# A change to a kernel

A Trainium2 kernel in raw Bass. Each change is traced through the code before it is run; then its result is given, and at the end why.

## The inputs

From the reference program:

~~~python
D_MODEL = 1024
BATCH = 1
SEQ = 512
DEPTH = 4
DEC_BATCH = 8
DEC_SEQ = 8
PAST_LEN = 1024
PAGE_SIZE = 128
N_MIXERS = 3
N_GMLP_LAYERS = (DEPTH + 2) // 3
N_CONV_LAYERS = (DEPTH + 1) // 3
N_MLA_LAYERS = DEPTH // 3
ALPHA = (2.0 * DEPTH) ** 0.25
BETA = (8.0 * DEPTH) ** -0.25
LN_EPS = 1e-5
RMS_EPS = 1e-6
GMLP_DIM = 2 * D_MODEL
GMLP_GROUPS = 8
GMLP_CHUNK = 128
CONV_WIDTH = 31
MLA_HEADS = 8
MLA_Q_RANK = 384
MLA_KV_RANK = 256
MLA_NOPE = 128
MLA_ROPE = 64
MLA_V = 128
ROPE_THETA = 10000.0
Q_BLOCK = 128
MLA_SCALE = (MLA_NOPE + MLA_ROPE) ** -0.5
FFN_DIM = ((8 * D_MODEL + 3 * 256 - 1) // (3 * 256)) * 256
kernel_name = 'hybrid_gmlp_conformer_mla_adaln_deepnorm_step'
~~~

The reference program's inputs, by name, type and shape:

~~~text
x_prompt: float32 [1, 512, 1024]
x_sample: float32 [8, 8, 1024]
cache_ckv: float32 [1, 80, 128, 256]
cache_krope: float32 [1, 80, 128, 64]
state_conv: float32 [1, 8, 30, 1024]
page_table: int32 [8, 8]
c_prompt: float32 [1, 1024]
c_sample: float32 [8, 1024]
ada_w: float32 [4, 1024, 6144]
ada_b: float32 [4, 6144]
ln_mix_g: float32 [4, 1024]
ln_mix_b: float32 [4, 1024]
ln_ffn_g: float32 [4, 1024]
ln_ffn_b: float32 [4, 1024]
ffn_w_gate: float32 [4, 1024, 2816]
ffn_w_up: float32 [4, 1024, 2816]
ffn_w_down: float32 [4, 2816, 1024]
gmlp_w_in: float32 [2, 1024, 4096]
gmlp_ln_g: float32 [2, 2048]
gmlp_ln_b: float32 [2, 2048]
gmlp_w_s: float32 [2, 8, 128, 128]
gmlp_b_s: float32 [2, 8, 128]
gmlp_w_out: float32 [2, 2048, 1024]
conv_w_pw1: float32 [1, 1024, 2048]
conv_b_pw1: float32 [1, 2048]
conv_w_dw: float32 [1, 31, 1024]
conv_b_dw: float32 [1, 1024]
conv_ln_g: float32 [1, 1024]
conv_ln_b: float32 [1, 1024]
conv_w_pw2: float32 [1, 1024, 1024]
conv_b_pw2: float32 [1, 1024]
mla_w_down: float32 [1, 1024, 704]
mla_g_q: float32 [1, 384]
mla_g_kv: float32 [1, 256]
mla_w_uq: float32 [1, 384, 1536]
mla_w_uk: float32 [1, 256, 8, 128]
mla_w_uv: float32 [1, 256, 8, 128]
mla_w_o: float32 [1, 1024, 1024]
~~~

## The kernel

This version passes the check below. Parts that the changes do not touch are left out, as marked.

~~~python
from contextlib import ExitStack
import numpy as np
import concourse.bass as bass
from concourse import mybir
F32 = mybir.dt.float32
F32R = mybir.dt.float32r
I32 = mybir.dt.int32
ACT = mybir.ActivationFunctionType
ALU = mybir.AluOpType
AX = mybir.AxisListType
P = 128
D = 1024
KT = D // P
SEQ = 512
DEC_B, DEC_T = 8, 8
NS = DEC_B * DEC_T
TOK = SEQ + NS
HALF = TOK // 2
HP = SEQ - HALF
TT = 5
DEPTH = 4
NC = 1 + DEC_B
# ... lines 23 to 29 left out
HEADS, NOPE, ROPE, VD = 8, 128, 64, 128
QR, KVR = 384, 256
DOWN = QR + KVR + ROPE
# ... lines 33 to 40 left out
SLOTS, BANKS = 5, 4
# ... lines 42 to 50 left out
RING_T = 4
SCORE_BANKS = (4, 5, 2, 3)
# ... lines 53 to 58 left out
    def up(self, k=1):
        self.n += k
        return self.n
# ... lines 62 to 67 left out
def trunk(nc, A, O):
    ctx = ExitStack()
    with ctx:
        def sem(name):
            return ctx.enter_context(nc.semaphore(name))
        top = [-(-nc.sbuf_base // 64) * 64]
        def at(name, shape, dt, offset):
            return nc.alloc_sbuf_tensor_at(name, shape, dt, offset=offset)
# ... lines 76 to 96 left out
        ident = sb("ident", [P, P])
# ... lines 98 to 109 left out
        epsl = sb("epsl", [P, 2])
# ... lines 111 to 115 left out
        HB = 2 * KT * TOK * 4
        h_at = region(HB)
# ... lines 118 to 122 left out
        LNB = 4 * TOK * 8
# ... lines 124 to 136 left out
        s_at = top[0]
# ... lines 138 to 171 left out
        ca = Place(a_at, HB, "conv-act")
        wd_in = ca("wd_in", [CW, D])
        prod_at = ca.at
        st_in = ca("st_in", [4 * CTX, 2, D])
        prods = (at("prod0", [P, DEC_B, DEC_T, CW], F32, prod_at), ca("prod1", [P, DEC_B, DEC_T, CW]))
        diag = ca("diag", [P, 2, PE_TAPS, P])
        sp3 = Place(s_at, SB, "mla")
        qn = sp3("qn", [P, HEADS, TOK])
        kn_at = sp3.at
# ... lines 181 to 186 stand in the diff
        mk = Place(kn_at, size([P, HEADS, SEQ]), "mla-kn")
        pgrT = mk("pgrT", [P, PAST])
        scx = mk("scx", [P, KVR])
        ctxs = mk("ctxs", [P, 2, HEADS, NS])
        ml = Place(ln_at, LNB, "mla-ln")
        ckv = ml("ckv", [P, TT, KVR])
        ckvT = ml("ckvT", [P, 2, TOK])
        krT = ml("krT", [P, TOK])
        kr2 = ml("kr2", [P, TT, 2, ROPE])
        qrs = ml("qrs", [P, DEC_B // 2, HEADS, DEC_T])
        smask = ml("smask", [P, DEC_B // 2, P])
        att = ml("att", [P, 4, 8])
        satt = ml("satt", [P, 8])
# ... lines 200 to 206 stand in the diff
        pg_a = ms("pg_a", [P, 2, PAGES, KVR])
        pt_at = ms.at
        uv = at("uv", [P, 2, D], F32, pt_at)
        pgT = ms("pgT", [P, 2, 2, PAST])
        pgrs = [ms("pgr0", [P, PAGES, 2, ROPE])]
        mp_ = Place(pt_at, 16384, "mla-h3")
        pexp = mp_("pexp", [P, 4, 512])
        pT = mp_("pT", [P, 2, 4, P])
        ma = Place(a_at, HB, "mla-act")
        dtok = ma("dtok", [P, TT, DOWN])
        qrt = ma("qrt", [P, TT, HEADS * ROPE])
        ukr = ma("ukr", [P, 2, D])
        rtab = ma("rtab", [P, TT, ROPE])
        gqk = ma("gqk", [P, QR + KVR])
        ssq = ma("ssq", [P, TT, 2])
        mb = Place(a_at, HB, "mla-act2")
        pg_b = mb("pg_b", [P, 2, PAGES, KVR])
        pgrs.append(mb("pgr1", [P, PAGES, 2, ROPE]))
        cmask = mb("cmask", [P, P])
        vtok = at("vtok", [P, 4, D], F32, w_hi_at)
        pg_c = at("pg_c", [P, 2, PAGES, KVR], F32, w_hi_at)
        pgrs.append(at("pgr2", [P, PAGES, 2, ROPE], F32, w_hi_at + size([P, 2, PAGES, KVR])))
        pgs = (pg_a, pg_b, pg_c)
        yo = at("yo", [P, 2, D], F32, s_at)
        ada_w1 = at("ada_w1", [P, ADA1, 2048], F32, s_at)
        assert s_at + ADA1 * 2048 * 4 <= hf_at
        pb = ctx.enter_context(nc.psum_tensor("pb", [P, 8, 512], F32))
# ... lines 234 to 243 left out
        acc_free = sem("acc_free")
        aux_ready = sem("aux_ready")
        aux_free = sem("aux_free")
# ... lines 247 to 279 left out
        diag_free = sem("diag_free")
        diag_ready = sem("diag_ready")
        st_ready = sem("st_ready")
        d_ready = sem("d_ready")
        ssq_ready = sem("ssq_ready")
# ... lines 285 to 290 stand in the diff
        qr_ready = sem("qr_ready")
        sc_ready = sem("sc_ready")
        nm_ready = sem("nm_ready")
        sc_free = sem("sc_free")
        p_ready = sem("p_ready")
# ... lines 296 to 298 left out
        pt_in = sem("pt_in")
# ... lines 300 to 302 left out
        uv_full = sem("uv_full")
# ... lines 304 to 306 left out
        def one(t, m, cols=slice(None)):
# ... lines 308 to 320 left out
        DCH = ((0, 256), (256, 256), (512, 192))
# ... lines 322 to 334 left out
        plan = Plan()
# ... lines 336 to 407 left out
        def plan_ffn(l):
# ... lines 409 to 427 left out
            plan.mark[l, "end"] = len(plan.srcs)
        for l in range(DEPTH):
            (plan_gmlp, plan_conv, plan_mla)[l % 3](l)
            plan.mark[l, "mix"] = len(plan.srcs)
            plan_ffn(l)
        N_UNITS = len(plan.srcs)
        landed = []
        for u in range(N_UNITS):
            landed.append(16 * len(plan.srcs[u]) + (landed[u - SLOTS] if u >= SLOTS else 0))
# ... lines 437 to 442 stand in the diff
                for blk in range(2):
                    for tt in tts:
                        yield blk, tt
            for blk in range(2, n_blocks):
                for tt in range(TT):
                    yield blk, tt
        @block.sync
        def _(sp):
# ... lines 451 to 460 left out
            for name in ("conv_b_pw1", "conv_b_dw", "conv_ln_g", "conv_ln_b", "conv_b_pw2", "c_prompt", "c_sample"):
                src = A[name].rearrange("l (m c) -> (l m) c", c=P)
# ... lines 463 to 466 left out
            for dst, src in loads:
                sp.dma_start(dst, src).then_inc(const_in, 16)
            U = Tally()
            def load_to(end):
                while U.n < end:
                    u = U.n
                    s = u % SLOTS
                    if u >= SLOTS:
                        sp.wait_ge(acc_ready, plan.freed[u - SLOTS])
                    at_ = 0
                    for src in plan.srcs[u]:
                        words = src.shape[1] * src.shape[2]
                        sp.dma_start(w_raw[:, s, at_:at_ + words].rearrange("p (k n) -> p k n", k=src.shape[1]), src
                                     ).then_inc(raw_full[s], 16)
                        at_ += words
                    U.up()
            AP = Tally()
            def ada_to(l, end):
                while AP.n < min(ADA_PAIRS * (l + 1), ADA_PAIRS * l + end):
# ... lines 486 to 488 left out
                    if p >= n:
                        sp.wait_ge(ada_used, AP.n - n + 1)
# ... lines 491 to 493 left out
            def ffn(l):
                if l + 1 < DEPTH:
                    load_to(plan.mark[l, "mix"])
                    if l == 1:
                        sp.wait_ge(out_done, OUTS * 16)
# ... lines 499 to 509 left out
            for l in range(DEPTH):
                j, t = l // 3, 2 * l
                if l % 3 == 0:
# ... lines 513 to 516 left out
                    sp.wait_ge(h_ready, 4 * t + 4)
                    for ph in range(2):
                        for g in range(4 * ph, 4 * ph + 4):
                            load_to(plan.mark[l, 0, 8] + 4 if g == 4 else plan.mark[l, ph, min(2 * (g % 4) + 3, 8)])
                            sp.wait_ge(a_ready, 8 + a_n.n - 4)
                            for n, name in enumerate(("gmlp_ln_g", "gmlp_ln_b")):
                                sp.dma_start(gbt[:, g % 2, n, :], A[name][j, g * 256:(g + 1) * 256]
                                             .partition_broadcast(P)).then_inc(gb_full[g % 2], 16)
                            sp.dma_start(bsb[:, g % 2, :], A["gmlp_b_s"][j, g:g + 1, :]
                                         .broadcast_to([P, P])).then_inc(gb_full[g % 2], 16)
                            a_n.up(4)
                elif l % 3 == 1:
# ... lines 529 to 535 stand in the diff
                    sp.wait_ge(pt_in, 16)
                    sp.wait_ge(sc_ready, 1)
                    sp.dma_start(cmask[:], A["c_causal"]).then_inc(mask_in, 16)
                    pairs = A["c_smask"].rearrange("r (p b) c -> b r p c", b=2)
                    for b in range(2):
                        sp.dma_start(smask[R * b:R * (b + 1)], pairs[b]).then_inc(mask_in, 16)
                    for p in range(DEC_B // 2):
                        if p == 2:
                            sp.wait_ge(acc_ready, plan.mark[l, "contexts"])
                        if p >= 3:
                            load_to(plan.mark[l, "q"] + SLOTS)
                            sp.wait_ge(pg_used, p - 2)
                        for b in range(2):
                            for g in range(PAGES):
                                n = (2 * p + b) * PAGES + g
                                page = sp.value_load(pt_sb[0:1, n:n + 1], min_val=0,
                                                     max_val=A["cache_ckv"].shape[1] - 1)
                                sp.dma_start(pgs[p % 3][:, b, g, :].unsqueeze(1), A["cache_ckv"][j, bass.ds(page, 1)]
# ... lines 554 to 556 left out
                    sp.wait_ge(nm_ready, 4 * HEADS + DEC_B // 2)
                    sp.dma_start(uv[:], A["mla_w_uv"][j].rearrange("(c p) h v -> p c (h v)", p=P)
                                 ).then_inc(uv_full, 16)
# ... lines 560 to 562 left out
            for tt in range(TT):
                sp.wait_ge(yo_ready, tt + 1)
                dst = (O["y_prompt"][0, tt * P:(tt + 1) * P, :] if tt < 4
                       else O["y_sample"].rearrange("b t d -> (b t) d"))
                sp.dma_start(dst, yo[0:dst.shape[0], tt % 2, :]).then_inc(y_out[tt % 2], 16)
            sp.wait_ge(y_out[0], 48)
            sp.wait_ge(y_out[1], 32)
            sp.wait_ge(out_done, OUTS * 16)
            for n in range(2):
                sp.wait_ge(vo_done[n], VOUTS * 16 + 16)
            sp.wait_ge(kv_out, 64)
        @block.gpsimd
        def _(pool):
            DG = Tally()
            def split_to(end):
                while U.n < end:
# ... lines 579 to 583 left out
                    nc.gpsimd.tensor_tensor(w_lo[:, s, 0:w], w_raw[:, s, 0:w], w_hi[:, s, 0:w].bitcast(F32),
                                            ALU.subtract).then_inc(split_full, 1)
                    U.up()
            U = Tally()
            def conv(l):
                for m in range(KT):
# ... lines 590 to 593 left out
                    nc.gpsimd.tensor_tensor(
                        diag[:, m % 2], ident[:].unsqueeze(1).to_broadcast([P, PE_TAPS, P]),
                        one(wdT, m, slice(0, PE_TAPS)).unsqueeze(2).to_broadcast([P, PE_TAPS, P]),
                        ALU.mult).then_inc(diag_ready, 1)
# ... lines 598 to 602 left out
                    nc.gpsimd.tensor_tensor(prods[m % 2][:], win, one(wdT, m).unsqueeze(1).unsqueeze(1)
                                            .to_broadcast([P, DEC_B, DEC_T, CW]), ALU.mult).then_inc(prod_ready, 1)
# ... lines 605 to 633 left out
        def _(pe):
            pe.sem_inc(diag_free, 2)
            U, G, X, AR, PR, AT, AB = [Tally() for _ in range(7)]
# ... lines 637 to 668 left out
            def aux_bank():
                pe.wait_ge(aux_free, X.n + 1)
                return BANKS + X.n % BANKS
            def product(out, ks, w_at, m_hi, m_lo, w_moves=False):
                n = len(ks)
                for q, k in enumerate(ks):
                    s, cols = w_at(k)
# ... lines 676 to 698 left out
            def transposes(parts):
                b = aux_bank()
                for n, (c0, src) in enumerate(parts):
                    rows, cols = src.shape
                    last = nc.tensor.transpose(pb[0:cols, b, c0:c0 + rows], src, ident[0:rows, 0:rows])
                last.then_inc(aux_ready, 1)
                X.up()
# ... lines 706 to 725 left out
            def two_banks(t, h):
                banks = []
# ... lines 728 to 732 left out
            def second_stats():
                mean_p, sq_p = two_banks(NT.n, 1)
                cols = half_cols(1)
# ... lines 736 to 780 left out
            def conv_stats(h):
                mean_p, sq_p = two_banks("conv", h)
                cols = half_cols(h)
# ... lines 784 to 790 left out
            def down_norm(kt, turn=False, by_half=False, late=0, between=None):
# ... lines 792 to 815 left out
                cols = half_cols(0)
# ... lines 817 to 852 left out
            for tt in range(TT):
                rows = P if tt < 4 else NS
# ... lines 855 to 949 left out
            def tok_major(chunk, tt, kts, hi, lo):
                slots, slot_of, n = chunk
                b = acc_bank()
                product(pb[:, b, 0:n], range(kts),
                        lambda k: (slots[slot_of(k)[0]], slice(slot_of(k)[1] * n, (slot_of(k)[1] + 1) * n)),
                        lambda k: hi[:, k, token_tile(tt)], lambda k: lo[:, k, token_tile(tt)],
                        w_moves=True).then_inc(acc_ready, 1)
                G.up()
            def mla(l):
                t = 2 * l
# ... lines 960 to 983 stand in the diff
                    for tt in range(TT):
                        tok_major((slots, lambda k: (0, k), 256), tt, 3, ql_hi, ql_lo)
                def absorb(h):
                    pe.wait_ge(acc_free, BANKS + nope_done[h])
                    b = acc_bank()
                    for c in range(2):
                        last = mm(pb[:, b, c * NS:(c + 1) * NS], ukT[:, h, c * P:(c + 1) * P], qn[:, h, SEQ:],
                                  True, True)
# ... lines 992 to 1003 stand in the diff
                    for hf_ in range(2):
                        half_product(s, 3, hf_, (ql_hi, ql_lo))
# ... lines 1006 to 1023 stand in the diff
                        pe.wait_ge(sc_free, 2 * i - 2)
                    qb = 2 * i // HEADS
                    N, q = (qb + 1) * P, slice(qb * P, (qb + 1) * P)
                    for n in (2 * i, 2 * i + 1):
                        mm(pb[:, SCORE_BANKS[n % 4], 0:N], qn[:, n % HEADS, q], kn[:, n % HEADS, 0:N], True, False)
                    for n in (2 * i, 2 * i + 1):
                        r = slice(n % 2 * ROPE, (n % 2 + 1) * ROPE)
                        mm(pb[:, SCORE_BANKS[n % 4], 0:N], qrT[r, n % HEADS // 2, q], krT[r, 0:N], False, True
                           ).then_inc(sc_ready, 1)
# ... lines 1033 to 1040 left out
                def contexts(n):
                    qb, h = divmod(n, HEADS)
                    pe.wait_ge(pt_copied, n + 1)
                    pe.wait_ge(acc_free, G.n + BANKS - 1)
                    for kb in range(qb + 1):
                        last = mm(pb[:, n % 2, 0:P], vtok[:, kb, h * P:(h + 1) * P], pT[:, n % 2, kb, :],
                                  kb == 0, kb == qb)
                    last.then_inc(acc_ready, 1)
# ... lines 1049 to 1055 stand in the diff
                    if i + 2 < NA // 2:
                        scores(i + 2)
                    for n in (2 * i, 2 * i + 1):
                        contexts(n)
                pe.wait_ge(sc_free, NA)
                pe.wait_ge(pt_copied, NA)
                pe.wait_ge(acc_free, G.n + BANKS)
# ... lines 1063 to 1082 left out
                def sample_scores(p):
                    pe.wait_ge(acc_free, G.n + BANKS)
                    score_banks[p] = []
                    for q in range(3):
# ... lines 1087 to 1094 left out
                        for n in range(2):
                            rows = slice(ROPE * n, ROPE * (n + 1))
# ... lines 1097 to 1105 left out
                for p in range(PAIRS):
# ... lines 1107 to 1109 left out
                    if p:
                        pe.wait_ge(aux_free, context)
                        turn_context()
                    pe.wait_ge(aux_free, X.n + BANKS - (1 if p else 0))
# ... lines 1114 to 1116 left out
                    pe.wait_ge(aux_free, X.n + BANKS)
# ... lines 1118 to 1153 left out
            for tt in range(TT):
                pe.wait_ge(xa_ready, 16 * 2 * DEPTH + (8 if tt < 2 else 16))
                cols = slice(tt * P, min((tt + 1) * P, TOK))
# ... lines 1157 to 1164 left out
        def _(act):
            fn = nc.scalar.activation
# ... lines 1167 to 1187 left out
            def apply(t, early, loads=None):
                for h in range(2):
# ... lines 1190 to 1194 left out
                    for g in range(2):
# ... lines 1196 to 1198 left out
                        for i in range(4):
# ... lines 1200 to 1202 left out
                            for dst in (hf[:, g, i, 0:w], h_hi[:, m, h * HALF:h * HALF + w]):
                                last = fn(dst, xa[:, m, h * HALF:h * HALF + w], ACT.Identity,
                                          scale=cs[:, t % RING_T, m, 0:1], bias=cb[:, t % RING_T, m, 0:1])
# ... lines 1206 to 1212 left out
            def residuals(t):
                act.wait_ge(h_ready, 4 * (t + 1))
                for h in range(2):
                    for m in range(KT):
                        fn(xa[:, m, half_cols(h)], xa[:, m, half_cols(h)], ACT.Identity,
                           scale=ag[:, t, m:m + 1], bias=ab[:, t, m:m + 1]).then_inc(xa_ready, 1)
            def final():
                t = 2 * DEPTH
                for h in range(2):
                    deviation(t, h)
                    for m in range(KT):
                        if m % 2 == 0:
                            act.wait_ge(n_ready, 8 * t + 4 * h + m // 2 + 1)
                        fn(xa[:, m, half_cols(h)], xa[:, m, half_cols(h)], ACT.Identity,
                           scale=ag[:, t, m:m + 1], bias=ab[:, t, m:m + 1]).then_inc(xa_ready, 1)
# ... lines 1228 to 1258 left out
            def gmlp(l):
# ... lines 1260 to 1273 left out
                def normalise_v(g):
# ... lines 1275 to 1279 left out
                    for tt in range(TT):
                        last = fn(vn[:, g % 2, tt, :], v_sb[:, tt, g * 256:(g + 1) * 256], ACT.Identity,
                                  scale=vrs[:, tt:tt + 1], bias=vnb[:, tt:tt + 1])
                    last.then_inc(vh_ready, 1)
                normalise_v(0)
                for g in range(GROUPS):
                    for i in (2 * g, 2 * g + 1):
                        for h in range(2):
                            act.wait_ge(acc_ready, G.n + 1)
                            if h == 0:
                                act.wait_ge(acc_free, BANKS + G.n)
# ... lines 1291 to 1295 left out
                        act.drain().then_inc(acc_free, 2)
                        if i % 2 == 0:
                            act.wait_ge(vn_ready, VNA.n + g + 1)
                            act.dma_start(O["new_gmlp_v_sample"][j].rearrange("b t c -> (b t) c")
                                          [:, g * 256:(g + 1) * 256], vn[NS:P, g % 2, 4, :]).then_inc(vo_done[g % 2], 16)
# ... lines 1301 to 1317 left out
            def conv(l):
                conv_first()
                residuals(2 * l)
                for m in range(KT):
# ... lines 1322 to 1324 left out
                    fn(sqy[:, m % 2, :], yc[:, m, :], ACT.Square).then_inc(ysq_ready, 1)
# ... lines 1326 to 1333 left out
                for h in range(2):
                    for g in range(2):
# ... lines 1336 to 1339 left out
                        for i in range(4):
                            m = 4 * g + i
                            last = fn(hf[:, g, i, :], yc[:, m, half_cols(h)], ACT.Silu,
                                      scale=par[:, C_CG + m:C_CG + m + 1], bias=par[:, C_CB + m:C_CB + m + 1])
# ... lines 1344 to 1346 left out
            def mla_loads():
                act.dma_start(rtab[:], A["c_rope"]).then_inc(mla_in, 16)
                act.dma_start(gqk[:, 0:QR], A["mla_g_q"][0].partition_broadcast(P)).then_inc(mla_in, 16)
                act.dma_start(gqk[:, QR:], A["mla_g_kv"][0].partition_broadcast(P)).then_inc(mla_in, 16)
                act.dma_start(ukr[:], A["mla_w_uk"][0].rearrange("(c p) h n -> p c (h n)", p=P)
                              ).then_inc(mla_in, 16)
                act.dma_start(pt_sb[:], A["page_table"].rearrange("b g -> (b g)").unsqueeze(0)
                              ).then_inc(pt_in, 16)
# ... lines 1355 to 1369 stand in the diff
                act.dma_start(o_kr.rearrange("(t p) c -> p t c", p=P), kr2[:, 0:4, 0, :]).then_inc(kv_out, 16)
                act.dma_start(O["new_ckv_sample"][0].rearrange("b t c -> (b t) c"), ckv[NS:P, 4, :]
                              ).then_inc(kv_out, 16)
# ... lines 1373 to 1383 stand in the diff
                    act.wait_ge(nm_ready, n + 1)
                    if n >= 4:
                        act.wait_ge(pt_ready, n - 3)
# ... lines 1387 to 1393 stand in the diff
                    act.wait_ge(pt_ready, n + 1)
                    if n >= 2:
                        act.wait_ge(acc_ready, G.n - 1)
                    fn(pT[:, n % 2, :, :].rearrange("p k q -> p (k q)")[:, 0:N], pb[:, 6 + n % 2, 0:N], ACT.Copy
                       ).then_inc(pt_copied, 1)
                    G.up()
                    if n % 2 and n + 4 < NA:
                        expo(n + 3)
                        expo(n + 4)
                for p in range(DEC_B // 2):
                    if p == 2:
                        act.wait_ge(pg_used, 2)
                        for q in range(4):
                            hs = slice(2 * q, 2 * q + 2)
                            fn(a_hi[:, hs, 0:SEQ], qn[:, hs, 0:SEQ], ACT.Copy).then_inc(ah_ready, 1)
                    act.wait_ge(nm_ready, NA + p + 1)
                    for q in range(3):
                        k0, k1 = (q * 512, (q + 1) * 512) if q < 2 else (PAST, PAST + P)
                        fn(sp_[:, k0:k1], pb[:, score_banks[p][q], 0:k1 - k0], ACT.Exp, scale=SCALE,
                           bias=satt[:, 0:1], accum_out=satt[:, 1 + q:2 + q])
# ... lines 1414 to 1435 left out
        def _(dve):
            v = nc.vector
            G, X, XR, SG = Tally(), Tally(), Tally(), Tally()
            ST, SQ, GB = Tally(), Tally(), [Tally(), Tally()]
            def aux():
                dve.wait_ge(aux_ready, XR.up())
                b = BANKS + X.n % BANKS
                X.up()
                return b
            def split(hi, lo, src):
                v.tensor_copy(hi, src)
                dve.drain()
                return v.tensor_tensor(lo, src, hi.bitcast(F32), ALU.subtract)
            dve.sem_inc(acc_free, BANKS)
            dve.sem_inc(aux_free, BANKS)
            dve.sem_inc(a_ready, 8)
            for n in range(2):
                dve.sem_inc(vo_done[n], 16)
# ... lines 1454 to 1458 left out
            for c0, rows in ((C_ADA, P), (C_ADA + P, DEPTH * ADA_M - P), (C_LN, P), (C_PW1, C_END - C_PW1)):
                v.tensor_copy(par[:, c0:c0 + rows], pb[:, aux(), 0:rows]).then_inc(aux_free, 1)
# ... lines 1461 to 1469 left out
            def ln_rows(kind, l):
                c0 = C_LN + 32 * kind + KT * l
                return par[:, c0:c0 + KT]
            AG, AC, PR = Tally(), Tally(), Tally()
# ... lines 1474 to 1478 left out
            def ada_coefs(l, g):
                def add(dst, e):
# ... lines 1481 to 1485 left out
                def scaled(t):
                    n = t % 2
                    tr = t % RING_T
                    if t:
                        gain, bias = [ln_rows(2 * (1 - n) + e, l - 1 + n).unsqueeze(2).to_broadcast([P, KT, NC])
# ... lines 1491 to 1503 left out
                t0, t1 = 2 * l % RING_T, (2 * l + 1) % RING_T
# ... lines 1505 to 1524 left out
            def add_norm(e, m, h):
                gp, gs = per_row(gate, e, m)
                dve.wait_ge(acc_ready, G.n + 1)
                ps = pb[:, G.n % BANKS, 0:HALF]
# ... lines 1529 to 1532 left out
                last_ = v.scalar_tensor_tensor(out=y, in0=ps[:, 0:w], scalar=gp, in1=y, op0=ALU.mult, op1=ALU.add)
                if h:
                    dve.drain()
                    ys = one(xa, m, slice(SEQ, TOK))
                    last_ = v.tensor_tensor(ys, ys, ps[:, HP:HALF], ALU.add)
# ... lines 1538 to 1681 left out
            def gmlp(l):
# ... lines 1683 to 1712 left out
                def gains(g):
# ... lines 1714 to 1716 left out
                    for n, op in enumerate((ALU.mult, ALU.add)):
                        last_ = v.tensor_tensor(vn[:, gg], vn[:, gg],
# ... lines 1719 to 1721 left out
                def gated_tile(i):
                    g = i // 2
                    m, q, bias = i % 8, i % 2, bsb[:, g % 2, :]
                    bp, bs_ = aux(), aux()
                    dve.wait_ge(aux_ready, XR.n)
                    pp, ps = pb[:, bp, :], pb[:, bs_, 0:NS]
# ... lines 1728 to 1740 left out
                    for cols, src in parts:
                        last_ = v.tensor_tensor(a_lo[:, m, cols], src, a_hi[:, m, cols].bitcast(F32), ALU.subtract)
# ... lines 1743 to 1760 left out
            def gated_in(m, h, q):
# ... lines 1762 to 1764 left out
                ps = pb[:, G.n % BANKS, 0:HALF]
# ... lines 1766 to 1776 left out
            def conv(l):
# ... lines 1778 to 1781 left out
                for m in range(KT):
                    v.tensor_copy(stT[:, m, :], pb[:, aux(), 0:DEC_B * CTX]).then_inc(aux_free, 1)
# ... lines 1784 to 1793 left out
                def taps(m):
# ... lines 1795 to 1807 left out
                    v.reduce_sum(ys, prods[m % 2][:], AX.X).then_inc(prod_used, 1)
                    v.scalar_tensor_tensor(out=yp, in0=pb[:, aux(), :], scalar=bd, in1=yp, op0=ALU.add, op1=ALU.add)
                    dve.drain().then_inc(aux_free, 2)
# ... lines 1811 to 1813 left out
                    for dst, n, c0 in ((st_p, CTX, 0), (st_s, NS, P)):
                        last_ = v.tensor_copy(dst[:, m * P:(m + 1) * P], pb[0:n, b, c0:c0 + P])
                    last_.then_inc(aux_free, 1)
# ... lines 1817 to 1841 left out
            def down_tokens(c, tt):
                c0, n = DCH[c]
                dve.wait_ge(acc_ready, G.n + 1)
                v.tensor_copy(dtok[:, tt, c0:c0 + n], pb[:, G.n % BANKS, 0:n]).then_inc(acc_free, 1)
                G.up()
            def mla_first():
                for n in range(4):
# ... lines 1849 to 1892 stand in the diff
                        dve.wait_ge(acc_ready, G.n + 1)
                        v.tensor_copy(qrt[:, tt, c * 256:(c + 1) * 256], pb[:, G.n % BANKS, 0:256]
                                      ).then_inc(acc_free, 1)
                        G.up()
                def rotate(tt):
                    q4 = qrt[:, tt, :].rearrange("p (h r) -> p h r", h=HEADS)
                    x1, x2 = q4[:, :, 0:half], q4[:, :, half:]
                    ra, rb = [rt[:, n, :].rearrange("p (h r) -> p h r", h=HEADS) for n in range(2)]
                    cos, sin = [rtab[:, tt, n * half:(n + 1) * half].unsqueeze(1).to_broadcast([P, HEADS, half])
# ... lines 1902 to 1913 left out
                def evac_q(h, hf_):
                    dve.wait_ge(acc_ready, G.n + 1)
                    v.tensor_copy(qn[:, h, half_cols(hf_)], pb[:, G.n % BANKS, 0:HALF]).then_inc(acc_free, 1)
                    G.up()
                def evac_absorbed(h):
                    dve.wait_ge(acc_ready, G.n + 1)
                    v.tensor_copy(qas[:, :, :, h, :], pb[:, G.n % BANKS, 0:2 * NS]
                                  .rearrange("p (c b t) -> p c b t", c=2, b=DEC_B)).then_inc(acc_free, 1)
                    G.up()
                for h in range(HEADS):
                    for hf_ in range(2):
                        evac_q(h, hf_)
                    if h:
                        evac_absorbed(h - 1)
                    if h < TT:
                        rotate(h)
# ... lines 1930 to 1936 stand in the diff
                    for n in range(2):
                        for hh in range(2):
                            last_ = v.tensor_copy(
                                qrs[ROPE * n:ROPE * (n + 1), :, 2 * q + hh, :],
                                ps[ROPE * hh:ROPE * (hh + 1)].rearrange("p (a b t) -> p b a t", b=2, t=DEC_T)[:, n])
                    last_.then_inc(aux_free, 1)
                dve.wait_ge(mask_in, 48)
                NA = 4 * HEADS
                def maxima(n):
                    qb = n // HEADS
                    dve.wait_ge(sc_ready, n + 1)
                    ps = pb[:, SCORE_BANKS[n % 4], :]
# ... lines 1949 to 1955 left out
                def scale_rows(n):
                    N = (n // HEADS + 1) * P
                    dve.wait_ge(sc_free, n + 1)
                    v.reciprocal(att[:, n % 4, 2:3], att[:, n % 4, 1:2])
                    dve.drain()
                    v.tensor_scalar(pexp[:, n % 4, 0:N], pexp[:, n % 4, 0:N], att[:, n % 4, 2:3], None, ALU.mult
                                    ).then_inc(p_ready, 1)
                def evac_context(n):
                    qb, h = divmod(n, HEADS)
                    dve.wait_ge(acc_ready, G.n + 1)
                    v.tensor_copy(qn[:, h, qb * P:(qb + 1) * P], pb[:, n % 2, 0:P]).then_inc(acc_free, 1)
# ... lines 1967 to 1975 stand in the diff
                    if i + 2 < NA // 2:
                        for n in (2 * i + 4, 2 * i + 5):
                            maxima(n)
                for n in (NA - 2, NA - 1):
                    evac_context(n)
                def evac_pages():
                    for dst in [pgT[:, n, c, q * 512:(q + 1) * 512] for n in range(2) for c in range(2)
                                for q in range(2)] + [pgrT[:, q * 512:(q + 1) * 512] for q in range(2)]:
                        dve.wait_ge(acc_ready, G.n + 1)
                        v.tensor_copy(dst, pb[:, G.n % BANKS, :]).then_inc(acc_free, 1)
                        G.up()
                def evac_sample_context(p):
                    bk = aux()
                    for c in range(2):
                        last_ = v.tensor_copy(
# ... lines 1991 to 1993 left out
                    last_.then_inc(aux_free, 1)
                evac_pages()
                PAIRS = DEC_B // 2
                for p in range(PAIRS):
                    banks = [aux() for _ in range(3)]
# ... lines 1999 to 2007 left out
                    v.tensor_scalar(satt[:, 0:1], satt[:, 4:5], -SCALE, None, ALU.mult).then_inc(nm_ready, 1)
# ... lines 2009 to 2014 left out
                    dve.drain().then_inc(aux_free, 3)
                    if p:
                        evac_sample_context(p - 1)
                    for q in range(2):
                        v.tensor_copy(spT[:, 4 * q:4 * q + 4, :].rearrange("p g r -> p (g r)"), pb[:, aux(), :]
                                      ).then_inc(aux_free, 1)
                    v.tensor_copy(spT[:, 8, :], pb[:, aux(), 0:P]).then_inc(aux_free, 1)
                    v.tensor_scalar(scx[:], pb[:, aux(), 0:KVR], satt[:, 4:5], None, ALU.mult).then_inc(aux_free, 1)
                    dve.drain().then_inc(pg_used, 1)
                evac_sample_context(PAIRS - 1)
                def sample_values():
                    dve.wait_ge(acc_ready, G.n + 1)
                    split(a_hi[:, :, SEQ:], a_lo[:, :, SEQ:], pb[:, G.n % BANKS, :].rearrange("p (h t) -> p h t", h=HEADS)
                          ).then_inc(acc_free, 1)
# ... lines 2029 to 2077 left out
def constants():
# ... lines 2079 to 2091 left out
    half = ROPE // 2
# ... lines 2093 to 2097 left out
def kernel(**inputs):
# ... lines 2099 to 2103 left out
    for name, a in arrays.items():
        feeds["in_" + name] = a
        A[name] = nc.dram_tensor("in_" + name, a.shape, mybir.dt.from_np(a.dtype), kind="ExternalInput").ap()
# ... lines 2107 to 2111 left out
~~~

## The check

Each version is built for the chip and then run in the instruction-level simulator with its race detector on. The run must end, and the outputs must be finite and agree with the reference within bounds. A version can fail by a data race, a semaphore race, a deadlock, NaN or inf, wrong values, a read of memory that it has not written, or a refusal by the build. The simulator fills memory that was never written with NaN and refuses most reads of bytes that still belong to an earlier tile. The race detector takes semaphore waits and drains, with what follows from them, as order. Queue order serves between TensorE's matmuls and transposes, except in the row-tile case below; on another engine it does not order a compute instruction's write after an earlier compute instruction's read, whatever the distance. It also counts as data races, when nothing orders them, two engines on one PSUM bank and 32-partition quadrant, reads included; two matmuls from different row tiles of one tiling mode into one bank and quadrant; and two Pool instructions in which different Q7 cores both read or both write the same 16 partitions, the cores being counted from each operand's start partition. A wait on an engine's compute instruction covers its earlier compute instructions. Most reads of SBUF or PSUM bytes last written under another tensor's name are refused, padding included.

## Change 1, to the kernel above

~~~diff
--- before.py
+++ after.py
@@ -181,6 +181,8 @@
         kn = sp3("kn", [P, HEADS, SEQ])
         qr_at = sp3.at
         qrT = sp3("qrT", [P, HEADS // 2, TOK])
+        ukT = at("ukT", [P, HEADS, KVR], F32, qr_at)
+        rk = at("rk", [P, 2, TT * ROPE // 2], F32, s_at)
         sp_ = at("sp_", [P, PAST + P], F32, qr_at)
         spT = at("spT", [P, PAGES + 1, P], F32, qr_at + size([P, PAST + P]))
         qas = sp3("qas", [P, 2, DEC_B, HEADS, DEC_T])
@@ -200,7 +202,6 @@
         mh = Place(h_at, HB, "mla-h")
         ql_hi = mh("ql_hi", [P, 3, TOK], F32R)
         ql_lo = mh("ql_lo", [P, 3, TOK], F32R)
-        ukT = mh("ukT", [P, HEADS, KVR])
         rt = mh("rt", [P, 2, HEADS * ROPE // 2])
         uv0 = mh("uv0", [P, 2, D])
         ms = Place(h_at, HB, "mla-h2")
@@ -285,6 +286,11 @@
         mla_in = sem("mla_in")
         kv_ready = sem("kv_ready")
         kvt_ready = sem("kvt_ready")
+        vt_free = sem("vt_free")
+        uk_ready = sem("uk_ready")
+        kt_ready = sem("kt_ready")
+        kt_copied = sem("kt_copied")
+        ql_scaled = sem("ql_scaled")
         ah_ready = sem("ah_ready")
         kv_out = sem("kv_out")
         lat_ready = sem("lat_ready")
@@ -437,6 +443,7 @@
         block = ctx.enter_context(nc.Block())
         score_banks = {}
         expand_at = []
+        turn_at = []
         stat_banks = {}
         def first_order(n_blocks):
             for tts in ((0, 1), (2, 3, 4)):
@@ -529,7 +536,7 @@
                     a_n.up(16)
                 else:
                     load_to(plan.mark[l, "q"] - HEADS)
-                    sp.wait_ge(d_ready, 1)
+                    sp.wait_ge(d_ready, 1 + TT)
                     sp.dma_start(uv0[:], A["mla_w_uv"][j].rearrange("(c p) h v -> p c (h v)", p=P)
                                  ).then_inc(uv_full, 16)
                     load_to(plan.mark[l, "q"])
@@ -960,24 +967,40 @@
                 slots = {}
                 for h in range(2):
                     first_tokens(t, h, slots, (DCH[0][1], DCH[1][1]))
+                def turn_keys():
+                    pe.wait_ge(mla_in, 64)
+                    turn_at.append(X.n)
+                    for q in range(4):
+                        b = aux_bank()
+                        for i in range(4):
+                            hh, c = divmod(i, 2)
+                            last = nc.tensor.transpose(pb[:, b, i * P:(i + 1) * P],
+                                                       ukr[:, c, (2 * q + hh) * P:(2 * q + hh + 1) * P], ident[:])
+                        last.then_inc(uk_ready, 1)
+                        X.up()
                 for i, (c, tt) in enumerate(first_order(len(DCH))):
                     if i < 8:
                         continue
+                    if (c, tt) == (2, 0):
+                        turn_keys()
                     if c not in slots:
                         slots[c] = take_units(2)
                     tok_major((slots[c], lambda k: (k // 4, k % 4), DCH[c][1]), tt, KT, h_hi, h_lo)
-                pe.wait_ge(mla_in, 64)
-                for q in range(4):
-                    transposes([((hh * 2 + c) * P, ukr[:, c, (2 * q + hh) * P:(2 * q + hh + 1) * P])
-                                for hh in range(2) for c in range(2)])
+                pe.wait_ge(aux_free, X.n + BANKS)
+                pe.wait_ge(ql_scaled, 1)
+                for k in range(3):
+                    transposes([(tt * P, dtok[:, tt, k * P:(k + 1) * P]) for tt in range(4)])
+                    transposes([(0, dtok[:, 4, k * P:(k + 1) * P])])
                 pe.wait_ge(kv_ready, 1)
-                for k in range(6):
-                    def src(tt):
-                        if k < 3:
-                            return dtok[:, tt, k * P:(k + 1) * P]
-                        return ckv[:, tt, (k - 3) * P:(k - 2) * P] if k < 5 else kr2[:, tt, :, :].rearrange("p a n -> p (a n)")
-                    transposes([(tt * P, src(tt)) for tt in range(4)])
-                    transposes([(0, src(4))])
+                pe.wait_ge(acc_free, G.n + BANKS)
+                for k in range(3):
+                    for tt in range(TT):
+                        rows = (ckv[:, tt, k * P:(k + 1) * P] if k < 2
+                                else kr2[:, tt, :, :].rearrange("p a n -> p (a n)"))
+                        out = pb[:, k, tt * P:(tt + 1) * P] if tt < 4 else pb[:, 3, k * P:(k + 1) * P]
+                        last = nc.tensor.transpose(out, rows, ident[:])
+                    last.then_inc(kt_ready, 1)
+                pe.wait_ge(kt_copied, 5)
                 pe.wait_ge(lat_ready, 1)
                 for c in range(2):
                     slots = take_units(1)
@@ -992,12 +1015,10 @@
                     last.then_inc(acc_ready, 1)
                     G.up()
                 expand_at.append(X.n)
-                def expand(lhs, rhs):
-                    b = aux_bank()
+                def expand(b, lhs, rhs):
                     for c in range(2):
                         last = mm(pb[:, b, :], lhs(c), rhs(c), c == 0, c == 1)
                     last.then_inc(kvt_ready, 1)
-                    X.up()
                 nope_done = {}
                 for h in range(HEADS):
                     (s,) = take_units(1)
@@ -1006,18 +1027,21 @@
                     nope_done[h] = G.n
                     if h:
                         absorb(h - 1)
-                    expand(lambda c: ukr[:, c, h * P:(h + 1) * P], lambda c: ckvT[:, c, 0:SEQ])
+                    expand(aux_bank(), lambda c: ukr[:, c, h * P:(h + 1) * P], lambda c: ckvT[:, c, 0:SEQ])
+                    X.up()
                 absorb(HEADS - 1)
-                pe.wait_ge(uv_full, 16)
-                for tt in range(4):
-                    for q in range(2):
-                        expand(lambda c: ckvT[:, c, tt * P:(tt + 1) * P], lambda c: uv0[:, c, q * 512:(q + 1) * 512])
+                def values(tt, banks):
+                    for q, b in enumerate(banks):
+                        expand(b, lambda c: ckvT[:, c, tt * P:(tt + 1) * P], lambda c: uv0[:, c, q * 512:(q + 1) * 512])
                 pe.wait_ge(aux_free, X.n + BANKS)
                 pe.wait_ge(qr_ready, 1)
                 for q in range(4):
                     transposes([(tt * P, qrt[:, tt, q * P:(q + 1) * P]) for tt in range(4)])
                     transposes([(0, qrt[:, 4, q * P:(q + 1) * P])])
                 pe.wait_ge(acc_free, G.n + BANKS)
+                pe.wait_ge(uv_full, 16)
+                values(0, (0, 1))
+                values(1, (2, 3))
                 pe.wait_ge(aux_free, X.n + BANKS)
                 def scores(i):
                     if i >= 2:
@@ -1049,7 +1073,11 @@
                     G.up()
                 NA = 4 * HEADS
                 scores(0)
+                pe.wait_ge(vt_free, 4)
                 scores(1)
+                values(2, (6, 7))
+                values(3, (0, 1))
+                pe.wait_ge(vt_free, 8)
                 for i in range(NA // 2):
                     for n in (2 * i, 2 * i + 1):
                         turn_rows(n)
@@ -1355,15 +1383,28 @@
             def mla(l):
                 residuals(2 * l)
                 G.up(11)
-                act.wait_ge(d_ready, 1)
                 act.wait_ge(out_done, OUTS * 16)
-                for tt in range(TT):
-                    fn(qn[:, tt, 0:QR], dtok[:, tt, 0:QR], ACT.Square, accum_out=ssq[:, tt, 0:1])
-                    fn(kn[:, tt, 0:KVR], dtok[:, tt, QR:QR + KVR], ACT.Square, accum_out=ssq[:, tt, 1:2])
-                act.drain()
-                for n, width in enumerate((QR, KVR)):
-                    last = fn(ssq[:, :, n], ssq[:, :, n], ACT.Sqrt, scale=1.0 / width, bias=epsl[:, 1:2])
-                last.then_inc(ssq_ready, 1)
+                def square_sums(n, width, c0, tts):
+                    for tt in tts:
+                        if n or tt == 0:
+                            act.wait_ge(d_ready, 2 + tt if n else 1)
+                        fn(kn[:, tt, 0:width], dtok[:, tt, c0:c0 + width], ACT.Square, accum_out=ssq[:, tt, n:n + 1])
+                    act.drain()
+                    part_ = ssq[:, tts[0]:tts[-1] + 1, n]
+                    fn(part_, part_, ACT.Sqrt, scale=1.0 / width, bias=epsl[:, 1:2]).then_inc(ssq_ready, 1)
+                square_sums(0, QR, 0, range(TT))
+                for q in range(4):
+                    act.wait_ge(uk_ready, q + 1)
+                    fn(ukT[:, 2 * q:2 * q + 2, :].rearrange("p h c -> p (h c)"),
+                       pb[:, BANKS + (turn_at[0] + q) % BANKS, :], ACT.Copy).then_inc(aux_free, 1)
+                square_sums(1, KVR, QR, range(4))
+                square_sums(1, KVR, QR, range(4, TT))
+                for k in range(3):
+                    act.wait_ge(kt_ready, k + 1)
+                    fn(ckvT[:, k, 0:SEQ] if k < 2 else krT[:, 0:SEQ], pb[:, k, :], ACT.Copy).then_inc(kt_copied, 1)
+                fn(ckvT[:, :, SEQ:], pb[:, 3, 0:2 * P].rearrange("p (k t) -> p k t", k=2)[:, :, NS:], ACT.Copy
+                   ).then_inc(kt_copied, 1)
+                fn(krT[:, SEQ:], pb[:, 3, 2 * P + NS:3 * P], ACT.Copy).then_inc(kt_copied, 1)
                 act.wait_ge(kv_ready, 1)
                 o_ckv, o_kr = O["new_ckv_prompt"][0, 0], O["new_krope_prompt"][0, 0]
                 act.dma_start(o_ckv.rearrange("(t p) c -> p t c", p=P), ckv[:, 0:4, :]).then_inc(kv_out, 16)
@@ -1373,11 +1414,16 @@
                 act.dma_start(O["new_krope_sample"][0].rearrange("b t c -> (b t) c"), kr2[NS:P, 4, 0, :]
                               ).then_inc(kv_out, 16)
                 G.up(10 + 3 * HEADS)
-                for n in range(HEADS + 8):
+                for n in range(HEADS):
                     act.wait_ge(kvt_ready, n + 1)
-                    tt, q = divmod(n - HEADS, 2)
-                    fn(kn[:, n, :] if n < HEADS else vtok[:, tt, q * 512:(q + 1) * 512],
+                    fn(kn[:, n, :],
                        pb[:, BANKS + (expand_at[0] + n) % BANKS, :], ACT.Copy).then_inc(aux_free, 1)
+                def values(tt, banks):
+                    for q, b in enumerate(banks):
+                        act.wait_ge(kvt_ready, HEADS + 2 * tt + q + 1)
+                        fn(vtok[:, tt, q * 512:(q + 1) * 512], pb[:, b, :], ACT.Copy).then_inc(vt_free, 1)
+                values(0, (0, 1))
+                values(1, (2, 3))
                 NA = 4 * HEADS
                 def expo(n):
                     N = (n // HEADS + 1) * P
@@ -1387,7 +1433,11 @@
                     fn(pexp[:, n % 4, 0:N], pb[:, SCORE_BANKS[n % 4], 0:N], ACT.Exp, scale=SCALE,
                        bias=att[:, n % 4, 0:1], accum_out=att[:, n % 4, 1:2])
                     act.drain().then_inc(sc_free, 1)
-                for n in range(4):
+                for n in range(2):
+                    expo(n)
+                values(2, (6, 7))
+                values(3, (0, 1))
+                for n in range(2, 4):
                     expo(n)
                 for n in range(NA):
                     N = (n // HEADS + 1) * P
@@ -1849,44 +1899,60 @@
                     down_tokens(n // 2, n % 2)
             def mla(l):
                 half = ROPE // 2
+                def scale_queries():
+                    dve.wait_ge(mla_in, 64)
+                    dve.wait_ge(ssq_ready, 1)
+                    v.reciprocal(ssq[:, :, 0], ssq[:, :, 0])
+                    dve.drain()
+                    for tt in range(TT):
+                        last_ = v.scalar_tensor_tensor(out=dtok[:, tt, 0:QR], in0=dtok[:, tt, 0:QR],
+                                                       scalar=ssq[:, tt, 0:1], in1=gqk[:, 0:QR],
+                                                       op0=ALU.mult, op1=ALU.mult)
+                    last_.then_inc(ql_scaled, 1)
+                def latents(n, t0, t1):
+                    dve.wait_ge(ssq_ready, n)
+                    v.reciprocal(ssq[:, t0:t1, 1], ssq[:, t0:t1, 1])
+                    dve.drain()
+                    for tt in range(t0, t1):
+                        v.scalar_tensor_tensor(out=ckv[:, tt, :], in0=dtok[:, tt, QR:QR + KVR],
+                                               scalar=ssq[:, tt, 1:2], in1=gqk[:, QR:], op0=ALU.mult, op1=ALU.mult)
+                    cos, sin = rtab[:, t0:t1, 0:half], rtab[:, t0:t1, half:]
+                    x1, x2 = dtok[:, t0:t1, QR + KVR:QR + KVR + half], dtok[:, t0:t1, QR + KVR + half:]
+                    w = (t1 - t0) * half
+                    ra, rb = [rk[:, q, 0:w].rearrange("p (t r) -> p t r", t=t1 - t0) for q in range(2)]
+                    v.tensor_tensor(ra, x1, cos, ALU.mult)
+                    v.tensor_tensor(rb, x2, sin, ALU.mult)
+                    dve.drain()
+                    v.tensor_tensor(kr2[:, t0:t1, 0, 0:half], ra, rb, ALU.subtract)
+                    dve.drain()
+                    v.tensor_tensor(ra, x2, cos, ALU.mult)
+                    v.tensor_tensor(rb, x1, sin, ALU.mult)
+                    dve.drain()
+                    v.tensor_tensor(kr2[:, t0:t1, 0, half:], ra, rb, ALU.add)
+                    dve.drain()
+                    v.tensor_copy(kr2[:, t0:t1, 1, :], kr2[:, t0:t1, 0, :])
+                    dve.drain()
+                def evac_latents(ks):
+                    for k in ks:
+                        for cols, src in ((slice(0, SEQ), slice(0, SEQ)), (slice(SEQ, TOK), slice(NS, P))):
+                            split(ql_hi[:, k, cols], ql_lo[:, k, cols], pb[:, aux(), src]).then_inc(aux_free, 1)
                 for i, (c, tt) in enumerate(first_order(len(DCH))):
-                    if i >= 4:
-                        down_tokens(c, tt)
-                dve.drain().then_inc(d_ready, 1)
-                for q in range(4):
-                    v.tensor_copy(ukT[:, 2 * q:2 * q + 2, :].rearrange("p h c -> p (h c)"), pb[:, aux(), :]
-                                  ).then_inc(aux_free, 1)
-                dve.wait_ge(mla_in, 64)
-                dve.wait_ge(ssq_ready, 1)
-                v.reciprocal(ssq[:], ssq[:])
-                dve.drain()
-                for tt in range(TT):
-                    v.scalar_tensor_tensor(out=dtok[:, tt, 0:QR], in0=dtok[:, tt, 0:QR], scalar=ssq[:, tt, 0:1],
-                                           in1=gqk[:, 0:QR], op0=ALU.mult, op1=ALU.mult)
-                    v.scalar_tensor_tensor(out=ckv[:, tt, :], in0=dtok[:, tt, QR:QR + KVR], scalar=ssq[:, tt, 1:2],
-                                           in1=gqk[:, QR:], op0=ALU.mult, op1=ALU.mult)
-                cos, sin = rtab[:, :, 0:half], rtab[:, :, half:]
-                x1, x2 = dtok[:, :, QR + KVR:QR + KVR + half], dtok[:, :, QR + KVR + half:]
-                ra, rb = [rt[:, n, 0:TT * half].rearrange("p (t r) -> p t r", t=TT) for n in range(2)]
-                v.tensor_tensor(ra, x1, cos, ALU.mult)
-                v.tensor_tensor(rb, x2, sin, ALU.mult)
-                dve.drain()
-                v.tensor_tensor(kr2[:, :, 0, 0:half], ra, rb, ALU.subtract)
-                dve.drain()
-                v.tensor_tensor(ra, x2, cos, ALU.mult)
-                v.tensor_tensor(rb, x1, sin, ALU.mult)
-                dve.drain()
-                v.tensor_tensor(kr2[:, :, 0, half:], ra, rb, ALU.add)
-                dve.drain()
-                v.tensor_copy(kr2[:, :, 1, :], kr2[:, :, 0, :])
-                dve.drain().then_inc(kv_ready, 1)
-                for k in range(6):
-                    for n, (cols, src) in enumerate(((slice(0, SEQ), slice(0, SEQ)), (slice(SEQ, TOK), slice(NS, P)))):
-                        ps = pb[:, aux(), src]
-                        if k < 3:
-                            split(ql_hi[:, k, cols], ql_lo[:, k, cols], ps).then_inc(aux_free, 1)
-                        else:
-                            v.tensor_copy(ckvT[:, k - 3, cols] if k < 5 else krT[:, cols], ps).then_inc(aux_free, 1)
+                    if i < 4:
+                        continue
+                    down_tokens(c, tt)
+                    if (c, tt) == (1, TT - 1):
+                        dve.drain().then_inc(d_ready, 1)
+                        X.up(4)
+                    if c == 2:
+                        dve.drain().then_inc(d_ready, 1)
+                        if tt == 1:
+                            scale_queries()
+                        if tt == TT - 2:
+                            latents(2, 0, 4)
+                evac_latents((0,))
+                latents(3, 4, TT)
+                dve.sem_inc(kv_ready, 1)
+                evac_latents((1, 2))
                 dve.drain().then_inc(lat_ready, 1)
                 for c in range(2):
                     for tt in range(TT):
@@ -1930,7 +1996,7 @@
                     elif h == TT:
                         dve.drain().then_inc(qr_ready, 1)
                 evac_absorbed(HEADS - 1)
-                X.up(HEADS + 8)
+                X.up(HEADS)
                 for q in range(4):
                     v.tensor_copy(qrT[:, q, 0:SEQ], pb[:, aux(), :]).then_inc(aux_free, 1)
                     ps = pb[:, aux(), NS:P]
@@ -1967,9 +2033,12 @@
                     G.up()
                 for n in range(4):
                     maxima(n)
+                for n in range(2):
+                    scale_rows(n)
                 for i in range(NA // 2):
-                    for n in (2 * i, 2 * i + 1):
-                        scale_rows(n)
+                    if i + 1 < NA // 2:
+                        for n in (2 * i + 2, 2 * i + 3):
+                            scale_rows(n)
                     if i:
                         for n in (2 * i - 2, 2 * i - 1):
                             evac_context(n)
~~~

### Trace

**Step 1. Hunks in order.**
- SBUF: `ukT` moves from the h region to `qr_at` (over `qrT`). `rk` is new at `s_at` (over `qn`). In `mh`, `rt` and `uv0` slide down.
- Semaphores `vt_free`, `uk_ready`, `kt_ready`, `kt_copied`, `ql_scaled`, and list `turn_at`.
- SP: the `uv0` load waits `d_ready` 1 + TT.
- PE: `turn_keys` comes before block (2, 0). Query rows are turned in aux banks, latent rows in banks 0 to 3. Half of `values` runs after `scores(0)`.
- ACT: split square sums into `kn`, copies of `ukT`, `ckvT`, `krT`, and `values` interleaved with `expo`.
- DVE: `scale_queries`, `latents`, `evac_latents`, `X.up(HEADS)`, and `scale_rows` one pair ahead.

**Step 2. `d_ready` and `ssq_ready`.** The order is (0,0),(0,1),(1,0),(1,1),(0,2),(0,3),(0,4),(1,2),(1,3),(1,4),(2,0)...(2,4). DVE gives `d_ready` 1 at (1,4), then 2 to 6. ACT waits 1 for queries, `2 + tt` = 2..5 for the first key group, and 6 for the last. At (2,1) DVE waits `ssq_ready` 1, which needs only `d_ready` 1. At (2,3) it has posted 5 before `latents(2, 0, 4)`, which needs exactly 5. At the end 6 is posted before `latents(3, 4, TT)`. No cycle among these.

**Step 3. Does scaling `dtok` in place overtake ACT's squares?** ACT reads columns 0:QR, drains, then its Sqrt raises `ssq_ready`; DVE waits for it. Columns 384:640 are written by blocks 1 and 2, and each later square waits its own count. The squares go to `kn[:, tt, 0:width]`, with `act.drain()` between the three groups. Closed.

**Step 4. `ukT` and `rk`.** `ukT` is 8 x 256 x 4 = 8192 bytes, inside `qrT`'s 4 x 576 x 4 = 9216. PE's last read is `absorb(7)`. DVE writes `qrT` after `evac_absorbed(HEADS - 1)`, whose `acc_ready` wait covers it. `rk` is 2 x 160 x 4 = 1280 bytes over `qn` head 0. ACT no longer squares into `qn`, and drains follow each use of `rk` before `evac_q`.

**Step 5. Aux counts.** `turn_keys` takes four banks and posts `uk_ready`, not `aux_ready`. DVE answers with `X.up(4)` and leaves XR alone. ACT frees four, and PE then waits `aux_free` at X.n + BANKS. The six query transposes fill four banks. `evac_latents((0,))` frees two before DVE waits for `ssq_ready` 3, so all six can issue. `HEADS` expansions match `X.up(HEADS)`.

**Step 6. Banks 0 to 3 in the latent turn.** PE waits `acc_free` at G.n + BANKS. Bank k is complete at `kt_ready` k + 1, and bank 3 after k = 2, which is when ACT reads it. PE waits `kt_copied` 5 before reusing them. The copies are [P,2,64] from [P,2,64] and [P,64] from columns 320:384. While ACT reads bank 0, PE writes banks 1, 2 and 3. No collision.

**Step 7. Banks of `values`.** `values(0)` and `values(1)` use 0 to 3, while `scores(0)` uses 4 and 5. `vt_free` 4 precedes `scores(1)` on 2 and 3 and the reuse of 0 and 1. Banks 6 and 7 are clear by the `aux_free` wait. `vt_free` 8 comes before `turn_rows`. The PSUM side holds.

**Step 8. Where does `uv0` now lie?** In `mh`, from `h_at`: `ql_hi` 3 x 576 x 4 = 6912, `ql_lo` to 13824, `rt` 2 x 256 x 4 = 2048 to 15872, then `uv0` 8192 bytes, 15872 to 24064. Before, with `ukT` of 8192 in front, it was 24064 to 32256. `Place`'s body is left out, but all these sizes are multiples of 64, so alignment to 64 adds nothing. With PAGES = 8 (1024 / 128), `pg_a` is 2 x 8 x 256 x 4 = 16384, so `pt_at` is at 16384. `pgT` then takes 16384 and `pgr0` 4096: the sum 36864 equals HB = 2 x 8 x 576 x 4, which confirms the layout. `pexp` is at `pt_at`: 16384 to 24576. So `uv0` overlaps the last 512 bytes of `pg_a` and nearly all of `pexp`.

**Step 9. When is `uv0` read last?** Before the change every product with `uv0` was issued ahead of `scores(0)`. Now PE issues `values(0)`, `values(1)`, `scores(0)`, the `vt_free` 4 wait, `scores(1)`, then `values(2, (6, 7))` and `values(3, (0, 1))`, with rhs `uv0[:, c, q * 512:(q + 1) * 512]`.

**Step 10. Is `expo(0)` held back?** ACT finishes `values(1)`, giving `vt_free` 4, and goes to `expo(0)`, waiting `nm_ready` 1. DVE's `maxima(0)` needs `mask_in` 48 and `sc_ready` 1, and neither needs PE to go past `scores(0)`. `fn(pexp[:, n % 4, 0:N], ...)` writes bytes 16384 to 16896, which are `uv0[:, 0, 128:256]`. `expo(1)` writes 18432 to 18944, which are `uv0[:, 0, 640:768]`. ACT's first wait on a late value product, `kvt_ready` HEADS + 5, comes in `values(2, (6, 7))`, after both. No wait orders either write with PE's reads in `values(2)` and `values(3)`. `vt_free` 4 releases PE into `scores(1)` while ACT goes on to `expo(0)`, so the write plausibly even lands before the read.

**Step 11. A second writer.** SP's page loads for p = 0 wait `pt_in` and `sc_ready` 1, and that is again only `scores(0)`. The page b = 1, g = 7 fills `pg_a` bytes 15360 to 16384, of which 15872 to 16384 are `uv0[:, 0, 0:128]`. Nothing orders this DMA with `values(2)` either. `sc_ready` 1 used to cover every `uv0` read.

**Step 12. The rest.** `scale_rows` ahead: at i = 1 DVE needs `expo(5)`, which ACT issues after copying n = 1, which needs only PE's turns of rows 0 and 1. `contexts(2)` waits for DVE's `evac_context`, which follows. No cycle appears.

**Step 13. Weighing.** The counts, aux banks and new PSUM uses hold. The fault is in SBUF: removing `ukT` from `mh` puts `uv0` under `pexp` and the tail of `pg_a`, while half its reads moved behind `scores(0)`. The missing order exists on every schedule. If the write lands first, the read meets another tensor's bytes, but that depends on timing. The forecast is a data race.

Verdict before the run: it fails with a data race (chance of passing: 4 in 100).

### Result

The version failed with a data race.

~~~text
RaceCondition: Single-core race (core 0)
WRITE(pexp_139) without proper synchronization with prior op READ(uv0_134) which is PE instruction #11345, but this WRITE is only synchronized with PE instructions through #11335.
Prior Instruction I-16681 :  PE Matmult out=[dt.float32@pb_set:[[4096, 128], [1, 512]]] in=[dt.float32@uv0_134_set:[[2048, 128], [1, 512]], dt.float32@ckvT_124_set+384:[[1152, 128], [1, 128]]] start_tensor_calc=True stop_tensor_calc=False tile_size=(128, 128) tile_position=(0, 0) 
Current Instruction I-28910 : ACT Activation wait:S[nm_ready]>=1 out=[dt.float32@pexp_139_set:[[2048, 128], [1, 128]], dt.float32@att_129_set+1:[[32, 128], [1, 1]]] in=[dt.float32@pb_set+2048:[[4096, 128], [1, 128]], dt.float32@att_129_set:[[32, 128], [1, 1]], 0.07216878364870322, 0] func=ActivationFunctionType.Exp 
~~~

## Trying a fix

Steps 8 to 10 found it: the READ of uv0_134, with ckvT at +384, is `values(3, (0, 1))`; the WRITE of pexp_139, after nm_ready 1, is `expo(0)`. Moving uv0 past pexp and pg_a also closes step 11 and keeps the late products.

~~~diff
--- before.py
+++ after.py
@@ -204,5 +204,5 @@
         ql_lo = mh("ql_lo", [P, 3, TOK], F32R)
         rt = mh("rt", [P, 2, HEADS * ROPE // 2])
-        uv0 = mh("uv0", [P, 2, D])
+        uv0 = at("uv0", [P, 2, D], F32, h_at + size([P, 2, PAGES, KVR]) + size([P, 4, 512]))
         ms = Place(h_at, HB, "mla-h2")
         pg_a = ms("pg_a", [P, 2, PAGES, KVR])
~~~

`uv0` now takes bytes 24576 to 32768 of the h region: past `pg_a` and `pexp`, short of `pgr0`, clear of `rt`. It lies under `pT` and `pgT`. The first `pT` write waits `pt_ready`, raised by PE after all value products; `pgT` comes later still. `d_ready` 6 covers the old activations. The remaining risk is a second fault hidden by this one; the scores pipeline was recounted without finding one. Chance of passing: 86 in 100.

The patched version passed the check.

The run confirms the new place for `uv0`; it was not run on a chip. The patch cures the fault by address alone: it adds no wait and keeps the late value products and their overlap. The page load of step 11 is separated by the same line, though no run reported it. The raising of `pt_ready` in `turn_rows` is left out, but the printed code orders `pT` without it: ACT waits `kvt_ready` up to HEADS + 8 in `values(3, (0, 1))` before its first `pT` write.

## Why change 1 failed

When a tensor is placed over another and a different engine writes it, the other's last read must be ordered, by waits or drains, before that write. `sc_ready` 1 carries PE only as far as `scores(0)`; that was enough while all `uv0` products came before it. A chip is exposed too: the Trainium skill's overview says engines run in parallel and unsynchronised access to the same memory is a real hazard, so `vtok` could take exponentials for weights (not run).

The trace in hindsight. Steps 8 to 10 decided it and hold: the byte ranges, the reads moved behind `scores(0)`, and the chain through `nm_ready` 1. Step 8 rested on the left-out body of `Place`; the race message confirms the overlap. Step 10's guess that the write lands first is not borne out: the message gives the read in `values(3)` as the prior operation, and that product is the last to read `uv0[:, 0, 128:256]`, so in that run the write came second. Which comes first on a chip stays open.

To carry over. When a change moves a tensor of an overlay to other bytes, or moves its reads later, recompute its byte range against the next phase's tensors, and check that each overlapping writer is ordered, by waits or drains, after its last read.
